# A change to a kernel

A Trainium2 kernel in raw Bass. Each change is traced through the code before it is run; then its result is given, and at the end why.

## The inputs

From the reference program:

~~~python
D_MODEL = 1024
BATCH = 1
SEQ = 256
DEPTH = 1
N_MEM = 256
HEAD_DIM = 64
N_GMLP_GROUPS = 6
N_FOX_HEADS = 6
N_MEM_HEADS = 4
D_GMLP = N_GMLP_GROUPS * HEAD_DIM
D_FOX = N_FOX_HEADS * HEAD_DIM
D_MEMQ = N_MEM_HEADS * HEAD_DIM
D_MIX = D_GMLP + D_FOX + D_MEMQ
D_IN = 2 * D_GMLP + 3 * D_FOX + N_FOX_HEADS + D_MEMQ
CHUNK = 128
Q_BLOCK = 128
D_FF = 4 * D_MODEL
RMS_EPS = 1e-6
NEG_INF = -1e30
N_META = 16
D_SSD = D_MODEL
D_CONF = D_MODEL
D_MIX_2 = D_SSD + D_CONF
SSD_HEADDIM = 64
SSD_HEADS = D_SSD // SSD_HEADDIM
SSD_GROUPS = 4
SSD_HPG = SSD_HEADS // SSD_GROUPS
SSD_STATE = 128
SSD_CONV = 4
SSD_CHUNK = 128
D_XBC = D_SSD + 2 * SSD_GROUPS * SSD_STATE
CONF_KERNEL = 31
D_IN_2 = D_SSD + D_XBC + SSD_HEADS + 2 * D_CONF
PEER_HEADS = 8
PEER_NKEYS = 128
PEER_EXPERTS = PEER_NKEYS * PEER_NKEYS
PEER_DKEY = 256
PEER_TOPK = 16
PEER_BLOCK = 256
EPS = 1e-5
_drawn_inputs = setup_inputs
def setup_inputs(seed=0):
    out = dict(first_inputs(seed))
    for name, value in second_inputs(seed + 1).items():
        if name != "x":
            out[name + "_2"] = value
    return out
def setup_inputs(seed=0):
    import zlib
    import numpy as np
    out = dict(_drawn_inputs(seed))
    spreads = {}
    factors = {'norm_mem': 6.666,
     'norm_mix_w_2': 4.013,
     'ssd_conv_b_2': 8.0,
     'ssd_D_2': 62.6,
     'ssd_norm_w_2': 15.317,
     'conf_conv_b_2': 8.0,
     'conf_ln_g_2': 23.21,
     'conf_ln_b_2': 44.579,
     'norm_ffn_w_2': 16.738,
     'norm_final_w_2': 8.099,
     'gmlp_v_norm': 5.36}
    for name, (base, spread) in spreads.items():
        noise = np.random.default_rng([zlib.crc32(name.encode()), seed]).standard_normal(out[name].shape)
        drawn = base * np.exp(spread * noise) if base else spread * noise
        out[name] = __import__('jax').numpy.asarray(drawn.astype(out[name].dtype))
    for name, factor in factors.items():
        out[name] = (out[name] * factor).astype(out[name].dtype)
    return out
~~~

## The kernel

This version passes the check below. Parts that the changes do not touch are left out, as marked.

~~~python
import numpy as np
import concourse.bass as bass
from concourse import mybir
from contextlib import ExitStack
F32 = mybir.dt.float32
F32R = mybir.dt.float32r
BF16 = mybir.dt.bfloat16
U32 = mybir.dt.uint32
ALU = mybir.AluOpType
ACT = mybir.ActivationFunctionType
AX = mybir.AxisListType
VEC, VEC2 = {}, {"nffn": (0, 8)}
def _vec_table():
    at = 0
    for name, width in [("pre_mix", 8), ("post_mix", 8), ("pre_ffn", 8), ("post_ffn", 8), ("mem", 8),
                        ("vnorm", 3), ("bf", 6), ("mixw", 8), ("scw", 64), ("scb", 16), ("dtb", 16),
                        ("alog", 16), ("dskip", 8), ("snw", 8), ("ccw", 248), ("ccb", 8), ("lng", 8),
# ... lines 18 to 23 left out
C_U, C_ONL, C_LOW, NCSTB = 0, 128, 256, 384
# ... lines 25 to 27 left out
U_GLU, U_XB, U_Z, U_OC, U_OS, U_WQ, U_SK, U_DN, U_UP, NU = 93, 109, 125, 133, 141, 149, 165, 167, 295, 423
# ... lines 29 to 35 left out
XT_FREE = {2: ("xdt", 1), 3: ("xdt", 2), 4: ("bm", 1), 5: ("xdt", 3), 6: ("xdt", 4), 7: ("bm", 2)}
T_TOPK, T_EXP, T_GATES, T_TAB, T_GATE = 72, 72, 73, 74, 77
TAIL = 32768 - 13056
N_TK = 16 * 5 + 8 * 6 + 4 + 6
SEMS = ("one_set d_x0 d_x1 d_c1 d_cst d_vec d_mem d_sm d_out id16 mask "
# ... lines 41 to 47 stand in the diff
        "qc q_h q_l sk_mm sk_a sk_v tk_v tk_i tk_g ge_a ge_v tab_mm tab_a tab_v iota "
        "gs eb oa ob gm gh gl hh hl dn_half xt_in xt_out yb h3 fs d_nf fin").split()
def gate_steps_dn(c):
    n = max(0, c - T_GATE)
# ... lines 52 to 58 stand in the diff
        def sb(name, shape, dt=F32):
            return ctx.enter_context(nc.sbuf_tensor(name, shape, dt))
        def stack():
            return ctx.enter_context(ExitStack())
        def tensor(at, name, shape, dt=F32, side=None):
            return at.enter_context(nc.sbuf_tensor(name, shape, dt, side=side))
# ... lines 65 to 89 left out
        P0 = stack()
# ... lines 91 to 95 left out
        right = stack()
        XH = tensor(right, "XH", [128, 8, 272], F32R, "right")
        XL = tensor(right, "XL", [128, 8, 272], F32R, "right")
        P1 = stack()
        SQ1, T1, Y, FT = carve(tensor(P1, "plain1", [128, 8 * 272 * 2 + 2048 + 1536]),
                               [(8, 272), (8, 272), (8, 256), (3, 512)])
        P1a = stack()
        MEM, QT, KT, MQ, KM, FV, GV, VM, GU, MIX, LU, PB, PT, WS, WG, BSB = carve(
# ... lines 104 to 107 left out
        P1a.close()
        P1b = stack()
        F1H, F1L = (tensor(P1b, n, [128, 32, 256], F32R) for n in ("F1H", "F1L"))
        P1b.close()
        P1.close()
        P2 = stack()
# ... lines 114 to 120 stand in the diff
        XDT = [flat(YC)[:, 0:1024]] + [plain2[:, at:at + 1024] for at in (xb0, xb0 + 1024)]
        XDE = [flat(YC)[:, 1024:2048], plain2[:, xb0 + 2048:xb0 + 3072]]
        PREV = [plain2[:, xb0 + 3072:xb0 + 4096], XDE[1]]
        BM = [flat(SG)[:, 0:512], plain2[:, 24384:24896]]
        P2.close()
        P0.close()
        P3 = stack()
        QH, QL = (tensor(P3, n, [128, 16, 256], F32R) for n in ("QH", "QL"))
        QF, = carve(tensor(P3, "plain3", [128, 1536]), [(3, 512)])
        P3.close()
        P4 = stack()
# ... lines 132 to 143 left out
        right.close()
        right = stack()
# ... lines 146 to 149 left out
        ps = [ctx.enter_context(nc.psum_tensor(f"ps{i}", [128, 512], F32)) for i in range(8)]
        s = {n: ctx.enter_context(nc.semaphore(n)) for n in SEMS}
        d_raw = [ctx.enter_context(nc.semaphore(f"d_raw{i}")) for i in range(NRAW)]
        cv = [ctx.enter_context(nc.semaphore(f"cv{j}")) for j in range(8)]
        ident = cst[:, C_ID:C_ID + 128]
# ... lines 155 to 160 left out
        upper = cstb[:, C_U:C_U + 128]
# ... lines 162 to 164 left out
        def V(name, c=0, n=1):
            if name in VEC2:
                at = VEC2[name][0] + c
                return vec2[:, at:at + n]
            at = VEC[name][0] + c
            return vec[:, at:at + n]
# ... lines 171 to 176 left out
        DT, DA, DX, AN = (small[:, 128 + 48 * i:176 + 48 * i] for i in range(4))
        DC = small[:, 320:368]
# ... lines 179 to 181 left out
        DTA, DTt = t3(DX), t3(DT)
        sqv = Y[:, 0:3, :].rearrange("p a b -> p (a b)").rearrange("p (a b) -> p a b", b=64)
        gv12 = GV.rearrange("p a b -> p (a b)").rearrange("p (a b) -> p a b", b=64)
        per_head = lambda a: a.rearrange("p (h d) -> p h d", d=64)
        spread = lambda a, p, h: a.rearrange("p (h d) -> p h d", d=1).broadcast_to([p, h, 64])
        q4 = lambda a: a.rearrange("p (a b) -> p a b", b=128)
        chunk = ((0, 16), (16, 128), (144, 128))
        IXU = IX.bitcast(U32)
        LOW = -3.0e38
        fv_bank = lambda m, i: (5 + 2 * m + i) % 8
# ... lines 192 to 198 stand in the diff
        SQ_PRE, SQ_MEM, SQ_MIX, SQ_PFF, SQ_FF, SQ_IN2, SQ_LN, SQ_G, SQ_NF, SQ_FIN = 0, 4, 8, 12, 16, 20, 25, 29, 33, 37
        N_PRE, N_MEM, N_MIX, N_PFF, N_FF, N_IN2, N_LN, N_G, N_NF, N_FIN = 1, 2, 3, 4, 5, 6, 7, 8, 12, 13
        def load_weights(e, u):
            if u >= NRAW:
# ... lines 203 to 216 left out
        def tensor_program(e):
            def weights(u):
                e.wait_ge(s["lo"], u + 1)
            def three(out, w, x, first, last, shared=False):
                (wh, wl), (xh, xl) = w, x
                e.matmul(out, wh, xh, start=first, stop=False, skip_group_check=shared)
# ... lines 223 to 230 left out
            def h_unit(u, out, cols, middle=None):
# ... lines 232 to 237 left out
                t.then_inc(s["unit"], 1)
            def first_unit(u, out, i, xh, xl, nh, nl):
# ... lines 240 to 249 left out
                t.then_inc(s["unit"], 1)
# ... lines 251 to 253 left out
            half = lambda m: slice((m % 2) * 256, (m % 2) * 256 + 256)
# ... lines 255 to 376 left out
            def w_out_units():
                for c in range(8):
# ... lines 379 to 387 left out
                    t.then_inc(s["unit"], 1)
# ... lines 389 to 410 left out
            for m in range(32):
                g = m // 2
                if g >= 8 and m % 2 == 0:
                    e.wait_ge(s["f_relu"], g - 7)
# ... lines 415 to 418 left out
            for j in range(8):
                b = f2_bank(j // 2)
                if j % 2 == 0:
                    e.wait_ge(s["f_relu"], 9 + j // 2)
                for q in range(4):
                    u = U_F2 + 4 * j + q
                    weights(u)
                    for k in range(8):
                        if j == 0 and k % 2 == 0:
                            e.wait_ge(s["f_lo"], (q * 8 + k) // 2 + 1)
                        t = three(ps[b][:, half(j)], slot(u, slice(k * 128, k * 128 + 128)),
                                  (F1H[:, q * 8 + k, :], F1L[:, q * 8 + k, :]), q == 0 and k == 0, q == 3 and k == 7)
                    t.then_inc(s["unit"], 1)
# ... lines 432 to 437 left out
            for m in range(16):
                if m >= 8:
                    if m % 2:
                        e.wait_ge(s["gp"], (m - 8) // 2 + 1)
                    else:
                        e.wait_ge(s["sg"], (m - 8) // 2 + 1)
                if m == 0:
                    h_first(U_GLU, ps[in2_bank(0)][:, 0:272], C272, 2)
                else:
                    h_unit(U_GLU + m, ps[in2_bank(m)][:, 0:272], C272)
            for m in range(16):
                if m >= 8:
                    e.wait_ge(s["xb"], m - 7)
                elif m % 2:
                    e.wait_ge(s["gp"], (8 + m) // 2 + 1)
                else:
                    e.wait_ge(s["sg"], (8 + m) // 2 + 1)
# ... lines 455 to 464 stand in the diff
                for k in range(8):
# ... lines 466 to 478 stand in the diff
            for c, (at, n) in enumerate(chunk):
                for hf in range(2):
                    b = xt_bank(n_t)
                    if n_t in XT_FREE:
                        e.wait_ge(s[XT_FREE[n_t][0]], XT_FREE[n_t][1])
                    for i in range(4):
                        t = e.transpose(ps[b][0:n, i * 128:i * 128 + 128], XO[:, hf * 4 + i, at:at + n], ident)
                    t.then_inc(s["xt_mm"], 1)
# ... lines 487 to 492 stand in the diff
                e.wait_ge(s[XT_FREE[n_t][0]], XT_FREE[n_t][1])
                for g in range(4):
                    t = e.transpose(ps[b][0:n, g * 128:g * 128 + 128], XO[:, 8 + g, at:at + n], ident)
                t.then_inc(s["bm_mm"], 1)
                n_t += 1
            for c in range(2):
                n = (16, 128)[c]
                for hf in range(2):
                    b = st_bank[2 * c + hf]
                    if c == 0:
                        if hf == 0:
                            e.wait_ge(s["dt_v"], 1)
                        else:
                            e.wait_ge(s["dc_a"], 2)
                    else:
                        e.wait_ge(s["st_a"], hf + 1)
                    e.wait_ge(s["bm"], c + 1)
                    e.wait_ge(s["xde"], c + 1)
                    for g in (2 * hf, 2 * hf + 1):
# ... lines 512 to 518 stand in the diff
                t = e.matmul(ps[2][:, 0:256], ones, CV[:, j, :], start=j == 0, stop=j == 7)
            t.then_inc(s["ln_mm"], 1)
            next(z)
            e.wait_ge(s["xdt"], 6)
# ... lines 523 to 529 stand in the diff
                for m in range(8):
                    weights(U_OC + m)
                    for k in range(8):
                        if m == 0 and k % 2 == 0:
                            e.wait_ge(s["yc_l"], k // 2 + 1)
                        t = three(ps[m // 2][:, half(m)], slot(U_OC + m, slice(k * 128, k * 128 + 128)),
                                  (YCH[:, 8 + k, :], YCL[:, 8 + k, :]), m % 2 == 0 and k == 0, False, True)
                    t.then_inc(s["unit"], 1)
                    yield
            def core_a(n):
                g, c = divmod(n, 2)
                at = 16 + 128 * c
                du = DTU[c][:, 4 * g:4 * g + 4, :]
                if n == 0:
                    e.wait_ge(s["du"], 2)
                    e.wait_ge(s["st_v"], 2)
                    e.wait_ge(s["z_out"], 4)
# ... lines 547 to 550 left out
                e.matmul(ps[4][:, :], low, du, start=True, stop=False)
                e.matmul(ps[4][:, :], ident16, msl.rearrange("p (a b) -> p a b", a=1).broadcast_to([128, 4, 128]),
                         start=False, stop=True).then_inc(s["c_d"], 1)
                if n:
                    e.wait_ge(s["cm"], n)
                e.matmul(ps[5][:, :], ones, du, start=True, stop=True).then_inc(s["c_a"], 1)
                if n:
                    e.wait_ge(s["ltm"], n)
                e.matmul(ps[6][:, 0:128], XO[:, 8 + g, at:at + 128], XO[:, 12 + g, at:at + 128], start=True,
                         stop=True).then_inc(s["c_c"], 1)
            def core_b(n):
                g, c = divmod(n, 2)
                e.wait_ge(s["ltm"], n + 1)
                e.wait_ge(s["cmm"], n + 1)
                if n:
                    e.wait_ge(s["cy"], 3 * n - 1)
# ... lines 567 to 572 stand in the diff
                    e.matmul(o, XDT[1 + c][:, h * 64:h * 64 + 64], LT[:, n % 2, r * 128:r * 128 + 128], start=True,
                             stop=False)
                    t = e.matmul(o, PREV[c][:, h * 64:h * 64 + 64], CM[:, n % 2, r * 128:r * 128 + 128], start=False,
                                 stop=True)
# ... lines 577 to 584 left out
            for n in range(10):
                if n < 8:
                    core_a(n)
                if n in (0, 1, 2, 4, 5, 6, 8, 9):
                    next(conformer)
# ... lines 590 to 593 left out
            for m in range(8):
# ... lines 595 to 600 left out
                t.then_inc(s["unit"], 1)
# ... lines 602 to 609 left out
            for m in range(2):
                weights(U_SK + m)
                for i in range(2):
                    for q in range(4):
# ... lines 614 to 626 left out
                        t.then_inc(s["unit" if n_s % 8 == 7 else "sk_mm"], 1)
# ... lines 628 to 696 left out
        def scalar_program(e):
# ... lines 698 to 745 left out
            for m in range(6):
# ... lines 747 to 752 left out
                if m % 2:
                    e.wait_ge(s["unit"], U_QK + m + 1)
                    for i in (m - 1, m):
                        dst, scale = (QT[:, i, :], 0.125) if i < 3 else (KT[:, i - 3, :], 1.0)
# ... lines 757 to 777 left out
            def side_units():
# ... lines 779 to 795 left out
                for n in range(2):
                    hi_to(U_VM + n + 3)
                    if n:
                        e.wait_ge(s["unit"], U_VM + 2)
                        for i in range(2):
                            e.activation(VM[:, i, :], ps[4 + i][:, 0:256], ACT.Copy).then_inc(s["vm_out"], 1)
# ... lines 802 to 805 left out
            for n in range(23):
# ... lines 807 to 815 left out
                if n > 2 and (n - 3) % 4 == 3:
                    k = (n - 3) // 4
                    e.wait_ge(s["av"], n - 2)
                    e.activation(MIX[:, 3 + k, :], ps[6 + k % 2][:, 0:256], ACT.Copy).then_inc(s["mixo"], 1)
                    e.wait_ge(s["mixo"], k + 1)
                    e.activation(MXH[:, 3 + k, :], MIX[:, 3 + k, :], ACT.Copy).then_inc(s["mx_h"], 1)
                if 2 <= n < 22:
# ... lines 823 to 827 left out
                    e.activation(PT[:, p % 4, 0:128 * nb], ps[2 if p < 12 else 5][:, 0:128 * nb],
                                 ACT.Copy).then_inc(s["pt"], 1)
# ... lines 830 to 833 left out
                if n in SPATIAL:
                    j = (n - 3) // 2
                    e.wait_ge(s["sp_v"], 2 * j + 2)
                    e.activation(MXH[:, j, :], MIX[:, j, :], ACT.Copy).then_inc(s["mx_h"], 1)
            hi_to(U_WO + 7 + 3)
            sqrt_table()
            e.wait_ge(s["unit"], U_WO + 8)
# ... lines 841 to 844 left out
            for c in range(0, 8, 2):
                e.wait_ge(s["xa"], c // 2 + 1)
# ... lines 847 to 849 left out
            for m in range(32):
                hi_to(U_F1 + m + 3)
                if m % 2:
                    g = m // 2
                    e.wait_ge(s["unit"], U_F1 + m + 1)
                    if g >= 3:
                        e.wait_ge(s["f_lo"], g - 2)
                    e.activation(FT[:, g % 3, :], ps[f1_bank(g)][:, :], ACT.Relu).then_inc(s["f_relu"], 1)
                    e.wait_ge(s["f_sq"], g + 1)
                    e.activation(flat(F1H[:, m - 1:m + 1, :]), FT[:, g % 3, :], ACT.Copy).then_inc(s["f_hi"], 1)
            for j in range(8):
                for q in range(4):
                    hi_to(U_F2 + 4 * j + q + 3)
                if j % 2:
                    p = ps[f2_bank(j // 2)]
                    e.wait_ge(s["unit"], U_F2 + 4 * j + 4)
                    square(SQ1[:, j - 1:j + 1, 0:256], pair(p[:, :]))
                    e.activation(flat(Y[:, j - 1:j + 1, :]), p[:, :], ACT.Copy).then_inc(s["y2"], 1)
# ... lines 868 to 870 left out
            for c in range(0, 8, 2):
                e.wait_ge(s["xa"], 4 + c // 2 + 1)
                square(SQ2[:, c:c + 2, 16:272], X[:, c:c + 2, :])
            root(N_IN2, 3, 272, 1.0 / 1024, eps5)
            e.wait_ge(s["tmeta"], 2)
            h_high(2, T2, 272, U_F2)
            def conv_first(j):
                e.wait_ge(s["gp"], j + 1)
# ... lines 879 to 884 stand in the diff
                if m % 2 == 0:
                    e.wait_ge(s["unit"], U_GLU + m + 1)
                    if j >= 2:
                        e.wait_ge(s["gp"], j - 1)
                    e.activation(SG[:, j % 2, :], ps[in2_bank(m)][:, 0:272], ACT.Sigmoid).then_inc(s["sg"], 1)
# ... lines 890 to 895 stand in the diff
                e.activation(XB[:, m, 3:275], ps[in2_bank(m)][:, 0:272], ACT.Copy).then_inc(s["xb"], 1)
                if m % 2:
                    e.wait_ge(s["xb"], m + 1)
# ... lines 899 to 904 stand in the diff
            def z_units():
                for m in range(8):
                    hi_to(U_Z + m + 3)
                    if m % 2:
                        e.wait_ge(s["unit"], U_Z + m + 1)
                        e.activation(flat(SZ[:, m - 1:m + 1, :]), ps[z_bank[m // 2]][:, :],
                                     ACT.Silu).then_inc(s["z_out"], 1)
                    yield
            z = z_units()
            next(z)
            e.wait_ge(s["dt_v"], 1)
            e.activation(DA, DT, ACT.Abs).then_inc(s["dt_a"], 1)
            e.wait_ge(s["dt_a"], 1)
            e.activation(DX, DA, ACT.Exp, scale=-1.0).then_inc(s["dt_a"], 1)
            e.wait_ge(s["dt_a"], 2)
            e.activation(DA, DX, ACT.Ln, bias=one_col).then_inc(s["dt_a"], 1)
            e.activation(AN[:, 0:16], V("alog", 0, 16), ACT.Exp).then_inc(s["dt_a"], 1)
            e.wait_ge(s["dc_mm"], 1)
# ... lines 923 to 928 stand in the diff
                e.wait_ge(s["bm_mm"], c + 1)
                e.activation(BM[c][0:n, :], ps[xt_bank(2 + 3 * c)][0:n, :], ACT.Copy).then_inc(s["bm"], 1)
            next(z)
            for hf in range(2):
# ... lines 933 to 938 stand in the diff
                e.wait_ge(s["ln_v"], c + 2)
                square(SQ2[:, c:c + 2, 0:256], CV[:, c:c + 2, :])
            root(N_LN, 3, 256, 1.0 / 1024, eps5)
            next(z)
            for j in range(8):
                e.wait_ge(s["ln_n"], j + 1)
                e.activation(CV[:, j, :], CV[:, j, :], ACT.Silu, bias=V("lnb", j)).then_inc(s["ln_s"], 1)
                e.wait_ge(s["ln_s"], j + 1)
                e.activation(YCH[:, 8 + j, :], CV[:, j, :], ACT.Copy).then_inc(s["yc_h"], 1)
            m = 0
            for n in range(10):
                if n < 8:
# ... lines 951 to 957 left out
                    e.activation(CM[:, n % 2, :], ps[5][:, :], ACT.Exp).then_inc(s["cm"], 1)
# ... lines 959 to 966 left out
                if n >= 3 and n % 2:
                    g = (n - 3) // 2
                    root(N_G + g, 4, 256, 1.0 / 256, eps5, g % 2)
                    for i in range(2):
                        e.wait_ge(s["gn"], 2 * g + i + 1)
                        e.activation(YCH[:, 2 * g + i, :], YC[:, 2 * g + i, :], ACT.Copy).then_inc(s["yc_h"], 1)
# ... lines 973 to 980 left out
            for m in range(16):
                hi_to(U_WQ + m + 3)
                if m % 2:
                    g = m // 2
                    e.wait_ge(s["unit"], U_WQ + m + 1)
                    if g >= 3:
                        e.wait_ge(s["q_l"], g - 2)
                    e.activation(QF[:, g % 3, :], ps[q_bank(g)][:, :], ACT.Copy).then_inc(s["qc"], 1)
                    e.wait_ge(s["qc"], g + 1)
                    e.activation(flat(QH[:, m - 1:m + 1, :]), QF[:, g % 3, :], ACT.Copy).then_inc(s["q_h"], 1)
            for m in range(2):
                hi_to(U_SK + m + 3)
                for i in range(2):
                    for q in range(4):
# ... lines 995 to 997 left out
                        e.activation(SC[i][:, 8 * m + 2 * q:8 * m + 2 * q + 2, :], sums[:, :, 0, :],
                                     ACT.Copy).then_inc(s["sk_a"], 1)
            def hidden_high(k):
                if k < 32:
# ... lines 1002 to 1004 left out
                    else:
                        e.wait_ge(s["unit"], U_UP + 4 * k - 4)
                    for at, n in ((0, 1), (1, 3)) if k == 0 else ((4 * k, 4),):
                        e.activation(flat(HH[:, at % 8:at % 8 + n, :]), flat(hid[:, at:at + n, :]),
                                     ACT.Copy).then_inc(s["hh"], 1)
            for c in range(128):
                hi_to(U_DN + c + 3)
                if c == 1:
                    e.wait_ge(s["xt_in"], 1)
                    e.wait_ge(s["nt"], 32)
                    for b in range(4):
                        e.activation(XT[:, b // 2, b % 2 * 512:b % 2 * 512 + 512], ps[4 + b][:, :],
                                     ACT.Copy).then_inc(s["xt_out"], 1)
# ... lines 1018 to 1045 left out
            for b in range(2):
                e.wait_ge(s["fs"], b + 1)
                e.activation(FS[:, 6 + b:7 + b], FS[:, 4 + b:5 + b], ACT.Sqrt, bias=eps5,
                             scale=1.0 / 1024).then_inc(s["rs"], 1)
# ... lines 1050 to 1054 left out
        def vector_program(e):
            made = [0]
            def lo_to(n):
                for u in range(made[0], min(n, NU)):
                    e.wait_ge(s["hi"], u + 1)
                    e.tensor_tensor(W[:, u % NSLOT, 1, :], raw[:, u % NRAW, :], W[:, u % NSLOT, 0, :],
                                    ALU.subtract).then_inc(s["lo"], 1)
                    made[0] = u + 1
# ... lines 1063 to 1111 left out
            e.tensor_tensor(sqv, gv12, gv12, ALU.mult).then_inc(s["vn_v"], 1)
# ... lines 1113 to 1117 left out
            e.tensor_tensor(gv12, gv12, vs.rearrange("p (a b) -> p a b", b=1).broadcast_to([128, 12, 64]),
                            ALU.mult).then_inc(s["vn_v"], 1)
# ... lines 1120 to 1125 left out
            for n in range(23):
                if n < 20:
# ... lines 1128 to 1135 left out
                    e.tensor_scalar(PB[:, n % 4, 0:end], PB[:, n % 4, 0:end], stat(n, 2), None,
                                    ALU.mult).then_inc(s["pb"], 1)
# ... lines 1138 to 1143 left out
                if n in SPATIAL:
# ... lines 1145 to 1148 left out
                    e.scalar_tensor_tensor(dst, ps[3][:, 0:256].rearrange("p (a b) -> p a b", b=128), V("vnorm", j),
                                           BSB[:, j, :].rearrange("p (a b) -> p a b", a=1).broadcast_to([128, 2, 128]),
                                           ALU.mult, ALU.add).then_inc(s["sp_v"], 1)
                    e.wait_ge(s["sp_v"], 2 * j + 1)
                    e.wait_ge(s["gu_out"], 2)
                    e.tensor_tensor(MIX[:, j, :], MIX[:, j, :], GU[:, j, :], ALU.mult).then_inc(s["sp_v"], 1)
                    mix_low(j)
            lo_to(U_WO + 7 + 3)
            def add_normed(gain, done, src):
                for c in range(10):
                    if c < 8:
                        e.scalar_tensor_tensor(Y[:, c, :], src(c), V(gain, c), RI[:, 0, 0:256], ALU.mult,
                                               ALU.mult).then_inc(s["yn"], 1)
                    if c >= 3 and c % 2:
                        e.wait_ge(s["yn"], done + c - 1)
                        e.tensor_tensor(flat(X[:, c - 3:c - 1, :]), flat(X[:, c - 3:c - 1, :]),
                                        flat(Y[:, c - 3:c - 1, :]), ALU.add).then_inc(s["xa"], 1)
# ... lines 1166 to 1169 left out
            for m in range(32):
                lo_to(U_F1 + m + 3)
                if m % 2:
                    g = m // 2
                    r = FT[:, g % 3, :]
                    e.wait_ge(s["f_relu"], g + 1)
                    e.tensor_tensor(r, r, r, ALU.mult).then_inc(s["f_sq"], 1)
                    e.wait_ge(s["f_hi"], g + 1)
                    e.tensor_tensor(flat(F1L[:, m - 1:m + 1, :]), r, flat(F1H[:, m - 1:m + 1, :]),
                                    ALU.subtract).then_inc(s["f_lo"], 1)
            for m in range(32):
                lo_to(U_F2 + m + 3)
            inverse(N_FF, 256)
            e.wait_ge(s["y2"], 4)
            add_normed("post_ffn", 8, lambda c: Y[:, c, :])
            inverse(N_IN2, 272)
            e.wait_ge(s["xa"], 8)
            e.wait_ge(s["unit"], U_GLU)
            e.tensor_tensor(T2[:, :, 0:16], META[:, :, :], RI[:, 0:1, 0:16].broadcast_to([128, 8, 16]),
                            ALU.mult).then_inc(s["tmeta"], 1)
            e.wait_ge(s["tmeta"], 1)
            e.tensor_tensor(T2[:, :, 0:16], T2[:, :, 0:16], V("mixw", 0, 8).rearrange("p (a b) -> p a b", b=1)
# ... lines 1192 to 1199 stand in the diff
                                                   CV[:, j, :], ALU.mult, ALU.add).then_inc(cv[j], 1)
                            yield
            convs = long_convs()
            for m in range(16):
                lo_to(U_GLU + m + 3)
                j = m // 2
                if m % 2:
                    e.wait_ge(s["unit"], U_GLU + m + 1)
                    e.wait_ge(s["sg"], j + 1)
# ... lines 1209 to 1215 stand in the diff
                if m % 2:
                    p = m // 2
                    e.wait_ge(s["xi"], m + 1)
                    e.wait_ge(s["pads"], 2)
                    for k in range(1, 4):
                        for r, i in enumerate((m - 1, m)):
                            if k > 1:
# ... lines 1223 to 1233 stand in the diff
            e.tensor_tensor(t3(DT), t3(ps[4][:, 0:48]), row3(V("dtb", 0, 16)), ALU.add).then_inc(s["dt_v"], 1)
            z_step(0)
            e.wait_ge(s["dt_a"], 3)
            e.scalar_tensor_tensor(DT, DT, 0.0, DA, ALU.max, ALU.add).then_inc(s["dt_v"], 1)
            e.wait_ge(s["dt_v"], 2)
# ... lines 1239 to 1244 stand in the diff
                n = chunk[c][1]
                for hf in range(2):
                    e.wait_ge(s["xt_mm"], 2 * c + hf + 1)
                    dst = XDT[c][0:n, hf * 512:hf * 512 + 512]
                    e.tensor_tensor(per_head(dst), per_head(ps[xt_bank(3 * c + hf)][0:n, :]),
# ... lines 1250 to 1255 stand in the diff
                e.wait_ge(s["st_mm"], 3 + hf)
                e.tensor_tensor(per_head(dst), per_head(PREV[0][:, hf * 512:hf * 512 + 512]),
                                spread(DC[:, 32 + 8 * hf:40 + 8 * hf], 128, 8), ALU.mult).then_inc(s["st_v"], 1)
                e.wait_ge(s["st_v"], 2 * hf + 1)
                e.tensor_tensor(dst, ps[st_bank[2 + hf]][:, :], dst, ALU.add).then_inc(s["st_v"], 1)
            z_step(5)
            for _ in convs:
                pass
            e.wait_ge(s["ln_mm"], 1)
            for j in range(8):
                e.scalar_tensor_tensor(CV[:, j, :], ps[2][:, 0:256], -1.0 / 1024, CV[:, j, :], ALU.mult,
                                       ALU.add).then_inc(s["ln_v"], 1)
            lo_to(U_Z + 6 + 3)
            inverse(N_LN, 256)
            lo_to(U_Z + 7 + 3)
            for j in range(8):
                e.scalar_tensor_tensor(CV[:, j, :], CV[:, j, :], V("lng", j), RI[:, 0, 0:256], ALU.mult,
                                       ALU.mult).then_inc(s["ln_n"], 1)
            for j in range(0, 8, 2):
                e.wait_ge(s["yc_h"], j + 2)
                e.tensor_tensor(YCL[:, 8 + j:10 + j, :], CV[:, j:j + 2, :], YCH[:, 8 + j:10 + j, :],
                                ALU.subtract).then_inc(s["yc_l"], 1)
            m = 0
            for n in range(10):
                if n < 8:
                    e.wait_ge(s["lt"], n + 1)
                    e.wait_ge(s["c_c"], n + 1)
# ... lines 1283 to 1288 stand in the diff
                if 1 <= n < 9:
                    g, c = divmod(n - 1, 2)
                    at = 16 + 128 * c
                    e.wait_ge(s["c_b"], n)
                    for i in range(2):
                        e.scalar_tensor_tensor(YC[:, 2 * g + i, 128 * c:128 * c + 128], XO[:, 2 * g + i, at:at + 128],
                                               V("dskip", 2 * g + i), ps[7][:, i * 128:i * 128 + 128], ALU.mult,
                                               ALU.add).then_inc(s["cy"], 1)
                    e.wait_ge(s["cy"], 3 * (n - 1) + 2)
                    y2 = YC[:, 2 * g:2 * g + 2, 128 * c:128 * c + 128]
                    e.tensor_tensor(y2, y2, SZ[:, 2 * g:2 * g + 2, 128 * c:128 * c + 128],
                                    ALU.mult).then_inc(s["cy"], 1)
                if n >= 3 and n % 2:
# ... lines 1302 to 1304 left out
                    for i in range(2):
                        e.scalar_tensor_tensor(YC[:, 2 * g + i, :], YC[:, 2 * g + i, :], V("snw", 2 * g + i),
                                               RI[:, k, 0:256], ALU.mult, ALU.mult).then_inc(s["gn"], 1)
                    e.wait_ge(s["yc_h"], 8 + 2 * g + 2)
                    e.tensor_tensor(YCL[:, 2 * g:2 * g + 2, :], YC[:, 2 * g:2 * g + 2, :], YCH[:, 2 * g:2 * g + 2, :],
                                    ALU.subtract).then_inc(s["yc_l"], 1)
            for m in range(8):
                lo_to(U_OS + m + 3)
                if m % 2:
                    j = m // 2
                    e.wait_ge(s["unit"], U_OS + m + 1)
# ... lines 1316 to 1425 left out
            def one_hots(q, n):
# ... lines 1427 to 1444 left out
                e.tensor_tensor(OB.rearrange("p t q a b -> p (t q) a b"), EB.rearrange("p (t q a) -> p t q a", t=4, q=1)
                                .broadcast_to([128, 4, 3, 128]), parts, ALU.mult).then_inc(s["ob"], 1)
            def gate_hidden(q, n):
# ... lines 1448 to 1451 left out
                e.tensor_tensor(hs, hs, ps[4 + g % 4][:, :].rearrange("p (t c) -> p c t", c=64),
                                ALU.mult).then_inc(s["gh"], 1)
# ... lines 1454 to 1500 left out
            for b in range(2):
# ... lines 1502 to 1504 left out
                for h in range(2):
                    x = XT[:, b, h * 512:h * 512 + 512]
                    e.scalar_tensor_tensor(x, x, FS[:, 8 + b:9 + b], NFIN[:, h * 512:h * 512 + 512], ALU.mult,
                                           ALU.mult).then_inc(s["fin"], 1)
        def gpsimd_program(e):
            e.memset(small[:, 471:472], 1.0).then_inc(s["one_set"], 1)
            e.wait_ge(s["d_sm"], 64)
            e.wait_ge(s["d_cst"], 16)
            e.tensor_tensor(WS, WS, upper.rearrange("p (a b) -> p a b", a=1).broadcast_to([128, 6, 128]),
                            ALU.mult).then_inc(s["ws"], 1)
            e.wait_ge(s["unit"], U_GLU)
# ... lines 1516 to 1539 stand in the diff
            sync_program(e)
        @block.scalar
        def _(e):
            scalar_program(e)
        @block.vector
        def _(e):
            vector_program(e)
        @block.gpsimd
        def _(e):
            gpsimd_program(e)
        @block.tensor
        def _(e):
# ... lines 1552 to 1635 left out
~~~

## The check

Each version is built for the chip and then run in the instruction-level simulator with its race detector on. The run must end, and the outputs must be finite and agree with the reference within bounds. A version can fail by a data race, a semaphore race, a deadlock, NaN or inf, wrong values, a read of memory that it has not written, or a refusal by the build. The simulator fills memory that was never written with NaN and refuses most reads of bytes that still belong to an earlier tile. The race detector takes semaphore waits and drains, with what follows from them, as order. Queue order serves between TensorE's matmuls and transposes, except in the row-tile case below; on another engine it does not order a compute instruction's write after an earlier compute instruction's read, whatever the distance. It also counts as data races, when nothing orders them, two engines on one PSUM bank and 32-partition quadrant, reads included; two matmuls from different row tiles of one tiling mode into one bank and quadrant; and two Pool instructions in which different Q7 cores both read or both write the same 16 partitions, the cores being counted from each operand's start partition. A wait on an engine's compute instruction covers its earlier compute instructions. Most reads of SBUF or PSUM bytes last written under another tensor's name are refused, padding included.

## Change 1, to the kernel above

~~~diff
--- before.py
+++ after.py
@@ -41,7 +41,7 @@
         "hi lo unit sq ssum rs ri nt nh nl mt mn_h mn_l "
         "fg_mm fg_v fg_a qk_out fv_out gu_out mq_out km_out vm_out vn_v vn_a ws "
         "sc mx ex rc pb tr pt av mixo mx_h mx_l sp_mm sp_v "
-        "yn xa f_relu f_sq f_hi f_lo y2 tmeta pads sg gp xb xi xc xs z_out "
+        "yn xa f_relu f_sq f_hi f_lo y2 tmeta pads sg gp xb xi xc xs z_out diag cp "
         "dt_mm dt_v dt_a du dc_mm dc_a xt_mm xdt bm_mm bm xde st_mm st_a st_v "
         "ln_mm ln_v ln_n ln_s yc_h yc_l h2 "
         "c_d c_a c_c c_b lt ltm cm cmm cy gn gy "
@@ -52,7 +52,9 @@
     return range(min(33, n * 2 // 3), min(33, (n + 1) * 2 // 3)) if c >= T_GATE else ()
 def gate_steps_up(c):
     return range(min(33, c * 3 // 5), min(33, (c + 1) * 3 // 5))
-CONV_AT = {3: (0, 1), 7: (2, 3), 11: (4, 5), 15: (6, 7)}
+CONV_AT = {3: (0, 1), 7: (2, 3)}
+PE_TAPS = [(j, k) for j, n in ((4, 8), (5, 8), (6, 31), (7, 31)) for k in range(n)]
+NDIAG = 64
 def build(nc, io, out_d):
     ctx = ExitStack()
     with ctx:
@@ -114,7 +116,12 @@
         plain2 = tensor(P2, "plain2", [128, 24896])
         SQ2, HT, T2, GP, CV, XB, XO, SZ, YC, SG = carve(plain2, [
             (8, 272), (8, 272), (8, 272), (8, 302), (8, 256), (16, 275), (16, 272), (8, 256), (8, 256), (2, 272)])
-        YCH, YCL = (tensor(P2, n, [128, 16, 256], F32R) for n in ("YCH", "YCL"))
+        P2a = stack()
+        YCH, YCL = (tensor(P2a, n, [128, 16, 256], F32R) for n in ("YCH", "YCL"))
+        P2a.close()
+        P2b = stack()
+        DIAG = tensor(P2b, "diag", [128, NDIAG, 128])
+        P2b.close()
         DTU = [plain2[:, at:at + 2048].rearrange("p (a b) -> p a b", b=128) for at in (8 * 272, 16 * 272)]
         LT, CM = (CV[:, 4 * i:4 * i + 4, :].rearrange("p (s a) b -> p s (a b)", s=2) for i in range(2))
         xb0 = 24 * 272 + 8 * 302 + 2048
@@ -192,7 +199,7 @@
         f1_bank = lambda g: (6 + g) % 8
         f2_bank = lambda j: (6 + j) % 8
         in2_bank = lambda m: (4 + m) % 8
-        z_bank = (5, 6, 7, 0)
+        z_bank = (5, 6, 5, 6)
         xt_bank = lambda n: 2 + n % 2
         st_bank = (4, 1, 4, 1)
         q_bank = lambda g: (5 + g) % 8
@@ -455,10 +462,27 @@
                 h_unit(U_XB + m, ps[in2_bank(m)][:, 0:272], C272)
             def z_units():
                 for m in range(8):
-                    if m % 2 == 0:
-                        e.wait_ge(s["xb"], (10, 11, 12, 13)[m // 2])
+                    if m < 4:
+                        if m % 2 == 0:
+                            e.wait_ge(s["xb"], 10 + m // 2)
+                    elif m % 2 == 0:
+                        e.wait_ge(s["z_out"], m // 2 - 1)
                     h_unit(U_Z + m, ps[z_bank[m // 2]][:, half(m)], slice(16, 272))
                     yield
+            def conv_taps():
+                for p, (j, k) in enumerate(PE_TAPS):
+                    if k == 0:
+                        e.wait_ge(s["xb"], 12 if j < 6 else 13)
+                        e.wait_ge(s["gp"], j + 1)
+                        e.wait_ge(s["pads"], 2)
+                    e.wait_ge(s["diag"], p + 1)
+                    e.matmul(ps[7 if j < 6 else 0][:, half(j)], DIAG[:, p % NDIAG, :], GP[:, j, 16 + k:272 + k],
+                             start=k == 0, stop=p + 1 == len(PE_TAPS) or PE_TAPS[p + 1][0] != j).then_inc(s["cp"], 1)
+                    yield
+            taps = conv_taps()
+            def tap(n):
+                for _ in range(n):
+                    next(taps, None)
             z = z_units()
             e.wait_ge(s["xb"], 9)
             for i, at in enumerate((0, 16, 144)):
@@ -466,13 +490,16 @@
                     t = e.matmul(ps[4][:, i * 16:i * 16 + 16], T2[:, k, at:at + 128], WDT[:, k, :], start=k == 0,
                                  stop=k == 7)
             t.then_inc(s["dt_mm"], 1)
+            tap(8)
             next(z)
+            tap(8)
             e.wait_ge(s["dt_v"], 3)
             e.wait_ge(s["xb"], 14)
             e.matmul(ps[1][0:16, 0:16], low[0:16, 0:16], DTA[0:16, 0, :], start=True, stop=True)
             e.matmul(ps[1][:, 16:32], low, DTA[:, 1, :], start=True, stop=True)
             e.matmul(ps[1][:, 32:48], ones, DTA[:, 1, :], start=True, stop=True).then_inc(s["dc_mm"], 1)
             next(z)
+            tap(8)
             n_t = 0
             e.wait_ge(s["xb"], 16)
             e.wait_ge(s["xs"], 8)
@@ -487,6 +514,8 @@
                     n_t += 1
                     if hf == 0:
                         next(z)
+                    else:
+                        tap(8)
                 if c == 2:
                     break
                 b = xt_bank(n_t)
@@ -512,7 +541,9 @@
                         t = e.matmul(ps[b][:, (g % 2) * 256:(g % 2) * 256 + 256], BM[c][0:n, g * 128:g * 128 + 128],
                                      XDE[c][0:n, g * 256:g * 256 + 256], start=True, stop=True)
                     t.then_inc(s["st_mm"], 1)
+            tap(8)
             next(z)
+            tap(len(PE_TAPS))
             e.wait_ge(s["xdt"], 5)
             for j in range(8):
                 e.wait_ge(cv[j], 31)
@@ -523,7 +554,8 @@
             column_sums(3, 256, SQ2, SQ_LN)
             next(z)
             def conformer_units():
-                e.wait_ge(s["z_out"], 4)
+                e.wait_ge(cv[6], 31)
+                e.wait_ge(cv[7], 31)
                 e.wait_ge(s["st_v"], 4)
                 e.wait_ge(s["ln_v"], 8)
                 e.wait_ge(s["rs"], N_LN)
@@ -567,6 +599,8 @@
                 else:
                     e.wait_ge(s["xdt"], 6)
                     e.wait_ge(s["st_v"], 4)
+                    e.wait_ge(cv[4], 8)
+                    e.wait_ge(cv[5], 8)
                 for r in range(4):
                     h = 4 * g + r
                     o = ps[7][64 * (r % 2):64 * (r % 2) + 64, (r // 2) * 128:(r // 2) * 128 + 128]
@@ -879,6 +913,19 @@
                 e.wait_ge(s["pads"], 2)
                 e.activation(CV[:, j, :], GP[:, j, 16:272], ACT.Identity, bias=V("ccb", j),
                              scale=V("ccw", 31 * j)).then_inc(cv[j], 1)
+            def diagonals():
+                e.wait_ge(s["unit"], U_GLU)
+                for p, (j, k) in enumerate(PE_TAPS):
+                    if p >= NDIAG:
+                        e.wait_ge(s["cp"], p - NDIAG + 1)
+                    e.activation(DIAG[:, p % NDIAG, :], ident, ACT.Copy,
+                                 scale=V("ccw", 31 * j + k)).then_inc(s["diag"], 1)
+                    yield
+            diags = diagonals()
+            def conv_out(j, n):
+                e.wait_ge(s["cp"], max(p for p, (i, _) in enumerate(PE_TAPS) if i == j) + 1)
+                e.activation(CV[:, j, :], ps[7 if j < 6 else 0][:, j % 2 * 256:j % 2 * 256 + 256], ACT.Identity,
+                             bias=V("ccb", j)).then_inc(cv[j], n)
             for m in range(16):
                 hi_to(U_GLU + m + 3)
                 j = m // 2
@@ -890,6 +937,8 @@
                 if m in CONV_AT:
                     for t in CONV_AT[m]:
                         conv_first(t)
+                for _ in range(2):
+                    next(diags)
             for m in range(16):
                 hi_to(U_XB + m + 3)
                 e.wait_ge(s["unit"], U_XB + m + 1)
@@ -899,6 +948,8 @@
                     for i in (m - 1, m):
                         e.activation(XO[:, i, :], XB[:, i, 0:272], ACT.Identity, bias=V("scb", i),
                                      scale=V("scw", 4 * i)).then_inc(s["xi"], 1)
+                for _ in range(2):
+                    next(diags)
             for i in range(0, 16, 2):
                 e.wait_ge(s["xc"], 3 * i + 6)
                 e.activation(flat(XO[:, i:i + 2, :]), flat(XO[:, i:i + 2, :]), ACT.Silu).then_inc(s["xs"], 1)
@@ -923,6 +974,10 @@
             e.activation(DC[0:16, 0:16], ps[1][0:16, 0:16], ACT.Exp).then_inc(s["dc_a"], 1)
             e.activation(DC[:, 16:48], ps[1][:, 16:48], ACT.Exp).then_inc(s["dc_a"], 1)
             next(z)
+            conv_out(4, 8)
+            conv_out(5, 8)
+            for _ in diags:
+                pass
             for c in range(2):
                 n = chunk[c][1]
                 next(z)
@@ -933,6 +988,8 @@
                 e.wait_ge(s["st_mm"], hf + 1)
                 e.activation(PREV[0][:, hf * 512:hf * 512 + 512], ps[st_bank[hf]][:, :], ACT.Copy).then_inc(s["st_a"], 1)
             next(z)
+            conv_out(6, 31)
+            conv_out(7, 31)
             next(z)
             sqrt_table()
             for c in range(0, 8, 2):
@@ -1192,8 +1249,8 @@
                             .broadcast_to([128, 8, 16]), ALU.mult).then_inc(s["tmeta"], 1)
             h_parts(2, T2, "mixw", 272, 16)
             def long_convs():
-                for tiles in ((0, 1), (2, 3), (4, 5), (6, 7)):
-                    for k in range(1, 31):
+                for tiles, first in (((0, 1), 1), ((2, 3), 1), ((4, 5), 8)):
+                    for k in range(first, 31):
                         for j in tiles:
                             e.wait_ge(cv[j], k)
                             e.scalar_tensor_tensor(CV[:, j, :], GP[:, j, 16 + k:272 + k], V("ccw", 31 * j + k),
@@ -1209,7 +1266,7 @@
                     e.tensor_tensor(GP[:, j, 30:302], ps[in2_bank(m)][:, 0:272], SG[:, j % 2, :],
                                     ALU.mult).then_inc(s["gp"], 1)
                 if m > 3:
-                    for _ in range(5):
+                    for _ in range(4):
                         next(convs, None)
             for m in range(16):
                 lo_to(U_XB + m + 3)
@@ -1223,11 +1280,11 @@
                                 e.wait_ge(s["xc"], 6 * p + 2 * (k - 2) + r + 1)
                             e.scalar_tensor_tensor(XO[:, i, :], XB[:, i, k:k + 272], V("scw", 4 * i + k), XO[:, i, :],
                                                    ALU.mult, ALU.add).then_inc(s["xc"], 1)
-                for _ in range(4):
+                for _ in range(2):
                     next(convs, None)
             def z_step(m):
                 lo_to(U_Z + m + 3)
-                for _ in range(15):
+                for _ in range(14):
                     next(convs, None)
             row3 = lambda a: a.rearrange("p (a b) -> p a b", a=1).broadcast_to([128, 3, 16])
             e.wait_ge(s["dt_mm"], 1)
@@ -1239,6 +1296,12 @@
             e.wait_ge(s["dt_a"], 4)
             e.scalar_tensor_tensor(t3(DX), t3(DT), -1.0, row3(AN[:, 0:16]), ALU.mult,
                                    ALU.mult).then_inc(s["dt_v"], 1)
+            lo_to(U_Z + 1 + 3)
+            e.wait_ge(s["dt_v"], 3)
+            for c in range(2):
+                e.tensor_tensor(DTU[c], upper.rearrange("p (a b) -> p a b", a=1).broadcast_to([128, 16, 128]),
+                                DTA[:, 1 + c, :].rearrange("p (a b) -> p a b", b=1)
+                                .broadcast_to([128, 16, 128]), ALU.mult).then_inc(s["du"], 1)
             z_step(1)
             e.wait_ge(s["xs"], 8)
             for c in range(3):
@@ -1250,6 +1313,11 @@
                                     spread(DTt[0:n, c, hf * 8:hf * 8 + 8], n, 8), ALU.mult).then_inc(s["xdt"], 1)
                     if hf == 0:
                         z_step(2 + c)
+                if c < 2:
+                    e.wait_ge(s["xdt"], 2 * c + 2)
+                    e.wait_ge(s["dc_a"], 2)
+                    e.tensor_tensor(per_head(XDE[c][0:n, :]), per_head(XDT[c][0:n, :]),
+                                    spread(DC[0:n, c * 16:c * 16 + 16], n, 16), ALU.mult).then_inc(s["xde"], 1)
             for hf in range(2):
                 dst = PREV[1][:, hf * 512:hf * 512 + 512]
                 e.wait_ge(s["st_a"], 2)
@@ -1283,6 +1351,11 @@
                     e.tensor_tensor(q4(LT[:, n % 2, :]), q4(LT[:, n % 2, :]),
                                     ps[6][:, 0:128].rearrange("p (a b) -> p a b", a=1).broadcast_to([128, 4, 128]),
                                     ALU.mult).then_inc(s["ltm"], 1)
+                    g, c = divmod(n, 2)
+                    e.wait_ge(s["cm"], n + 1)
+                    e.tensor_tensor(q4(CM[:, n % 2, :]), q4(CM[:, n % 2, :]),
+                                    XO[:, 12 + g, 16 + 128 * c:144 + 128 * c].rearrange("p (a b) -> p a b", a=1)
+                                    .broadcast_to([128, 4, 128]), ALU.mult).then_inc(s["cmm"], 1)
                 if n in (0, 1, 2, 4, 5, 6, 8, 9):
                     lo_to(U_OC + m + 3)
                     m += 1
@@ -1516,24 +1589,6 @@
             e.wait_ge(s["f_lo"], 16)
             e.memset(GP[:, :, 0:30], 0.0).then_inc(s["pads"], 1)
             e.memset(XB[:, :, 0:3], 0.0).then_inc(s["pads"], 1)
-            e.wait_ge(s["dt_v"], 3)
-            e.wait_ge(s["dt_mm"], 1)
-            for c in range(2):
-                e.tensor_tensor(DTU[c], upper.rearrange("p (a b) -> p a b", a=1).broadcast_to([128, 16, 128]),
-                                DTA[:, 1 + c, :].rearrange("p (a b) -> p a b", b=1)
-                                .broadcast_to([128, 16, 128]), ALU.mult).then_inc(s["du"], 1)
-            for c in range(2):
-                n = chunk[c][1]
-                e.wait_ge(s["xdt"], 2 * c + 2)
-                e.wait_ge(s["dc_a"], 2)
-                e.tensor_tensor(per_head(XDE[c][0:n, :]), per_head(XDT[c][0:n, :]),
-                                spread(DC[0:n, c * 16:c * 16 + 16], n, 16), ALU.mult).then_inc(s["xde"], 1)
-            for n in range(8):
-                g, c = divmod(n, 2)
-                e.wait_ge(s["cm"], n + 1)
-                e.tensor_tensor(q4(CM[:, n % 2, :]), q4(CM[:, n % 2, :]),
-                                XO[:, 12 + g, 16 + 128 * c:144 + 128 * c].rearrange("p (a b) -> p a b", a=1)
-                                .broadcast_to([128, 4, 128]), ALU.mult).then_inc(s["cmm"], 1)
         block = ctx.enter_context(nc.Block())
         @block.sync
         def _(e):
~~~

### Trace

1. Hunks in order.
- SEMS gains `diag` and `cp`. `CONV_AT` shrinks to tiles 0-3. `PE_TAPS` lists (4, 8 taps), (5, 8), (6, 31), (7, 31), which is 78 entries; `NDIAG` is 64.
- YCH/YCL move to stack P2a, and DIAG [128,64,128] to P2b over the same bytes.
- `z_bank` becomes (5,6,5,6).
- PE: new z waits, `conv_taps` into ps[7] (j 4,5) and ps[0] (j 6,7), `tap` calls, and changed waits in the conformer and core_b.
- ACT: `diagonals`, `conv_out`.
- DVE: a shorter `long_convs`, new step counts, and DTU, XDE and the CM multiply taken from Pool. Pool loses those three blocks.

2. Space. YCH plus YCL is 2·16·256·4 = 32768 bytes per partition; DIAG is 64·128·4 = 32768. No growth.

3. Does DIAG collide with YCH/YCL in time? ACT's first YCH write follows `conv_out(7, 31)`, which waits cp >= 78, so every matmul that reads DIAG is complete. YCL is written by DVE after `yc_h`. YCH is written before its PE reads. For the first DIAG writes, `e.wait_ge(s["unit"], U_GLU)` puts them after the feed-forward matmuls. Closed.

4. DIAG slots. ACT calls `next(diags)` twice in each of 16+16 iterations, so p = 0..63 without a cp wait. p=64 waits cp >= 1 and p=77 waits cp >= 14, so slot p % 64 has been read by matmul p-64. PE waits diag >= p+1. Slot order holds.

5. Tap operands. `GP[:, j, 16 + k:272 + k]` at k=30 is 46:302, inside 302. DIAG is fp32 [128,128], the output 256 fp32 columns, half a bank. PE waits gp j+1 and pads 2 at k==0. `start=k==0` for j=5 clears the bits of bank 7, but the group of j=4 has ended and its data stays, as the Trainium skill's PSUM page states for `first_mm`. The values hold.

6. Tap arithmetic. `conv_out(4, 8)` raises cv[4] to 8; DVE then runs k = 8..30, each waiting cv >= k, ending at 31. For j 6 and 7 the +31 goes straight to 31. The bias is added once, in `conv_out`. The Trainium skill's overview says compute semaphores increment by 1, without saying that a larger increment is refused; nothing printed decides it further.

7. Banks at first use. XB unit m uses (4+m)%8: bank 7 last at m=11 (xb 12), bank 0 at m=12 (xb 13), bank 5 at m=9 (xb 10), bank 6 at m=10 (xb 11). The taps wait xb 12 or 13, z waits 10 and 11. z m=4 reuses bank 5 after z_out 1, and m=6 bank 6 after z_out 2. core_a n=0 waits z_out 4. core_b n=0 waits cv[4], cv[5] >= 8 before bank 7, and the conformer waits cv[6], cv[7] >= 31 before bank 0. These entries and exits close.

8. Does DVE reach tiles (4,5) too early and hang? convs steps: GLU m=4..15 gives 48, XB 32, total 80; z_step(0) makes 94, z_step(1) 108, z_step(2) 122. The first two pairs take 120, so tile 4 begins in z_step(2). `conv_out(4, 8)` and `conv_out(5, 8)` need dc_mm (dt_v 3, already given) and cp 8 and 16, which PE issues before dc_mm. No cycle.

9. Moved Pool work. DTU overwrites HT/T2; DVE waits dt_mm 1 and then dt_v 3, which covers its own earlier accesses. XDE waits xdt 2c+2 and dc_a 2, which come from work not depending on XDE. The CM multiply waits cm n+1, and PE issues c_a before the c_c that gates ltm, so ACT can supply cm. The overwritten `g, c` is set again in `if 1 <= n < 9`. All operands are SBUF at partition 0. Each semaphore total (du 2, xde 2, cmm 8) is kept.

10. PE against ACT inside one tap bank: can ACT read one half while PE writes the other? Bank 7 first. `conv_out(4, 8)` waits cp >= 8, while j=5 writes half 1 with p=8..15. PE order is tap(8), z, tap(8), then dc_mm. ACT stands behind `e.wait_ge(s["dc_mm"], 1)`, and a wait on a PE matmul covers PE's earlier matmuls, so p=15 is complete. Bank 7 is safe.

11. Bank 0. j=6 is p=16..46 in `half(6)`, columns 0-255; j=7 is p=47..77 in `half(7)`, columns 256-511. `conv_out(6, 31)` waits cp >= 46+1 = 47. Count the PE taps: before z m0 (8), after it (16), after z m1 (24), then hf=1 of c=0,1,2 (32, 40, 48), then `tap(8)` after the state matmuls (56). Next `next(z)` runs z m=5, and `tap(len(PE_TAPS))` runs p=56..77, 22 matmuls of j=7 into ps[0].

12. What holds ACT before `conv_out(6, 31)`? ACT z calls: m0; m1 after dc_a; m2 and m3 in the BM loop; m4; then st_mm 1 and 2; then m5, which waits unit U_Z+6. That unit is the PE z m=5, issued before `tap(len(PE_TAPS))`. The strongest cp wait passed earlier is 16, from `conv_out(5, 8)`. With cp >= 47 already met, ACT may read ps[0] columns 0-255 as soon as U_Z+6 is counted, exactly when p=56..77 start writing ps[0] columns 256-511.

13. Does something on PE hold p=56..77 until that read? p < 64 needs diag already given, and p=64..77 needs diag 65..78, given by ACT before the BM loop. Neither side waits for the other. The columns differ, but bank and quadrants are the same; the Trainium skill's PSUM page calls a TensorE write with a ScalarE read there a collision even at disjoint columns. `conv_out(7, 31)` waits cp 78, but comes after the read. This one does not close.

14. Forecast. The build and the semaphore flow appear sound, and the values would be right. The fault met is the unordered pair on bank 0: ACT's read in `conv_out(6, 31)` against the matmuls of j=7. It follows from the printed waits on any schedule, so a data race is expected. A refusal of the +8 or +31 increments ranks well below it.

Verdict before the run: it fails with a data race (chance of passing: 6 in 100).

### Result

The version failed with a data race.

~~~text
PsumBankConflict: PSUM bank conflict (core 0): Activation READ(ps0) and the earlier PE WRITE(ps0) both use PSUM bank 0, partitions 0-31, and nothing orders them: the earlier instruction is PE instruction #3471 and engine Activation is only synchronized with PE instructions through #3461.
Prior Instruction I-10396 :  PE Matmult wait:S[diag]>=66 out=[dt.float32@ps0_set+256:[[512, 128], [1, 256]]] in=[dt.float32@plain2_set+8676:[[24896, 128], [1, 256]], dt.float32@diag_set+128:[[8192, 128], [1, 128]]] start_tensor_calc=False stop_tensor_calc=False tile_size=(128, 128) tile_position=(0, 0)  update:S[cp]++1
Current Instruction I-1940 : ACT Activation out=[dt.float32@plain2_set+10480:[[24896, 128], [1, 256]]] in=[dt.float32@ps0_set:[[512, 128], [1, 256]], dt.float32@vec_set+439:[[457, 128], [1, 1]], 1, 0] func=ActivationFunctionType.Identity  update:S[cv6]+=31
~~~

## Trying a fix

Steps 11 to 13 found it. PE #3471 waits `diag` >= 66, so it is p=65, j=7, k=18, writing ps0+256; ACT's I-1940 is `conv_out(6, 31)`, synchronized only through #3461. ACT must wait for the bank's last tap, 78; bank 7 likewise, 16.

~~~diff
--- before.py
+++ after.py
@@ -924,5 +924,5 @@
             diags = diagonals()
             def conv_out(j, n):
-                e.wait_ge(s["cp"], max(p for p, (i, _) in enumerate(PE_TAPS) if i == j) + 1)
+                e.wait_ge(s["cp"], max(p for p, (i, _) in enumerate(PE_TAPS) if i // 2 == j // 2) + 1)
                 e.activation(CV[:, j, :], ps[7 if j < 6 else 0][:, j % 2 * 256:j % 2 * 256 + 256], ACT.Identity,
                              bias=V("ccb", j)).then_inc(cv[j], n)
~~~

`conv_out` for j 4 and 5 now waits `cp` >= 16, and for 6 and 7 >= 78, so no tap can write the bank being read. PE issues p=15 before `dc_mm` and p=77 before `xdt` 5; all 78 diagonals precede the BM loop, so no cycle appears. No count or space changes. The remaining risk is a second fault hidden in the left-out core lines or the work moved from Pool; a pass is expected. Chance of passing: 85 in 100.

The patched version passed the check.

The pass confirms that waiting for the bank's last tap ends the race; the patched version was not run on a chip. It cures the fault, and gives up any overlap of tile 6's read with tile 7's remaining taps. For bank 7 the wait for `cp` >= 16 adds no order, since ACT's wait on `dc_mm` already covers p=15 (step 10); "bank 7 likewise" mends no fault there.

## Why change 1 failed

The rule that decides is the PSUM one, in the message and on the Trainium skill's PSUM page: two engines on one bank and 32-partition quadrant must be ordered, disjoint columns included.

Before the change no tap used PSUM. Bank 0 was the last entry of `z_bank`, and ACT read both halves at once, after the unit count that covers both.

A chip could be harmed: that page measures TensorE writes against ScalarE reads in one bank and quadrant as collisions with wrong data and error 1004.

The trace in hindsight. Steps 11 to 13 decided it, and they hold.

Step 6 left open whether a compute increment of 8 or 31 is refused. The runs settle that for the simulator: the patched version keeps both increments and passed. The patched version does not test step 10's closing of bank 7, because in it `conv_out(4, 8)` also waits cp >= 16.

To carry over. When matmul groups share a PSUM bank and quadrant in separate columns, check that another engine's access to one group's columns is ordered against every matmul of the other groups too: each of those matmuls must be complete before the access, or must itself wait for it. A wait for the last matmul on the columns being read is not enough while another group still writes the bank.
